# A change to a kernel

A Trainium2 kernel in Tile for eight cores. Each change is traced through the code before it is run; then its result is given, and at the end why.

## The inputs

From the reference program:

~~~python
D_MODEL = 1024
BATCH = 1
SEQ = 512
DEPTH = 2
HEAD_DIM = 64
MIX_WIDTH = D_MODEL
FOURIER_WIDTH = MIX_WIDTH // 2
N_HEADS = (MIX_WIDTH - FOURIER_WIDTH) // HEAD_DIM
N_KV_HEADS = 2
KV_GROUP = N_HEADS // N_KV_HEADS
WINDOW = 128
BLOCK = 128
ROPE_THETA = 10000.0
D_FF = 2816
CONV_WIDTH = 3
EPS = 1e-6
Q_COLS = N_HEADS * HEAD_DIM
KV_COLS = N_KV_HEADS * HEAD_DIM
IN_COLS = FOURIER_WIDTH + Q_COLS + 2 * KV_COLS
kernel_name = "hybrid_fourier_swa_convffn_encoder"
_drawn_inputs = setup_float32
def setup_float32(seed: int = 0) -> dict:
    key = jax.random.key(0)
    ks = jax.random.split(key, 16)
    f32 = jnp.float32
    res_scale = (2.0 * DEPTH) ** -0.5
    def nrm(k, shape, scale):
        return jax.random.normal(k, shape, f32) * scale
    return {
        "x": nrm(ks[0], (BATCH, SEQ, D_MODEL), 1.0),
        "norm1": 1.0 + nrm(ks[1], (DEPTH, D_MODEL), 0.02),
        "w_in": nrm(ks[2], (DEPTH, D_MODEL, IN_COLS), D_MODEL ** -0.5),
        "w_fourier": nrm(ks[3], (DEPTH, FOURIER_WIDTH, FOURIER_WIDTH), FOURIER_WIDTH ** -0.5),
        "b_fourier": nrm(ks[4], (DEPTH, FOURIER_WIDTH), 0.02),
        "q_norm": 1.0 + nrm(ks[5], (DEPTH, HEAD_DIM), 0.02),
        "k_norm": 1.0 + nrm(ks[6], (DEPTH, HEAD_DIM), 0.02),
        "sink": nrm(ks[7], (DEPTH, N_HEADS), 0.5),
        "g_fourier_out": 1.0 + nrm(ks[8], (DEPTH, FOURIER_WIDTH), 0.02),
        "g_attn_out": 1.0 + nrm(ks[9], (DEPTH, Q_COLS), 0.02),
        "w_o": nrm(ks[10], (DEPTH, MIX_WIDTH, D_MODEL), MIX_WIDTH ** -0.5 * res_scale),
        "norm2": 1.0 + nrm(ks[11], (DEPTH, D_MODEL), 0.02),
        "w_up": nrm(ks[12], (DEPTH, D_MODEL, 2 * D_FF), D_MODEL ** -0.5),
        "conv_w": nrm(ks[13], (DEPTH, CONV_WIDTH, 2 * D_FF), CONV_WIDTH ** -0.5),
        "conv_b": nrm(ks[14], (DEPTH, 2 * D_FF), 0.02),
        "w_down": nrm(ks[15], (DEPTH, D_FF, D_MODEL), D_FF ** -0.5 * res_scale),
    }
def setup_float32(seed=0):
    import zlib
    import numpy as np
    out = dict(_drawn_inputs(seed))
    spreads = {}
    factors = {'norm1': 3.169,
     'b_fourier': 3.3,
     'q_norm': 6.724,
     'k_norm': 7.362,
     'sink': 8.0,
     'g_fourier_out': 6.714,
     'g_attn_out': 5.834,
     'norm2': 5.515,
     'conv_b': 5.217}
    for name, (base, spread) in spreads.items():
        noise = np.random.default_rng([zlib.crc32(name.encode()), seed]).standard_normal(out[name].shape)
        drawn = base * np.exp(spread * noise) if base else spread * noise
        out[name] = __import__('jax').numpy.asarray(drawn.astype(out[name].dtype))
    for name, factor in factors.items():
        out[name] = (out[name] * factor).astype(out[name].dtype)
    return out
def setup_inputs():
    return {k: jnp.asarray(v).astype(jnp.bfloat16) for k, v in setup_float32(0).items()}
~~~

## The kernel

This version passes the check below. Lines that stand in the diff are not repeated here, as marked.

~~~python
import numpy as np
import ml_dtypes
import concourse.bass as bass
from concourse import mybir
# ... lines 5 to 10 stand in the diff
GROUPS = [list(range(8))]
NEG = -60000.0
def input_shard_spec():
    return {"w_down": (None, ALL, None)}
def _tok(r, f):
    return 32 * r + f if f < 32 else 256 + 32 * r + (f - 32)
def _consts():
    bf = ml_dtypes.bfloat16
    n = 512
    own = np.array([[_tok(r, f) for f in range(64)] for r in range(8)])
    gtok = np.array([[[_tok(r, 4 * p + g) for g in range(4)] for p in range(16)] for r in range(8)]).reshape(128, 4)
    idx = np.arange(n)
    ang = 2.0 * np.pi * ((idx[:, None] * idx[None, :]) % n) / n
    C = np.cos(ang) / np.sqrt(n)
    S = np.sin(ang) / np.sqrt(n)
    dft = np.stack([C, -S], 0).reshape(2, 4, 128, n).transpose(2, 0, 1, 3)
    seq = np.zeros((8, 128, 4, 2, 64), np.float32)
    for r in range(8):
        seq[r, :, :, 0, :] = C[gtok][:, :, own[r]]
        seq[r, :, :, 1, :] = S[gtok][:, :, own[r]]
    d = 64
    inv = 1.0 / (10000.0 ** (np.arange(0, d, 2, dtype=np.float32) / d))
    a = own[:, None, :].astype(np.float32) * inv[None, :, None]
    cos = np.cos(a)
    sin = np.sin(a)
    cos64 = np.concatenate([cos, cos], 1)
    sin64 = np.concatenate([-sin, sin], 1)
    rope = np.stack([np.concatenate([cos64, cos64], 1), np.concatenate([sin64, sin64], 1)], 2)
    natural = own.reshape(-1)
    maskT = np.where(np.abs(own[:, :, None] - natural[None, None, :]) <= 128, 0.0, NEG)
    perm = np.zeros((128, 128))
    for i in range(128):
        j = i + 32 if (i % 64) < 32 else i - 32
        perm[j, i] = 1.0
    blk = np.zeros((128, 128))
# ... lines 46 to 65 stand in the diff
    K = {k: nc.inline_tensor(v, name="cst_" + k) for k, v in _consts().items()}
    out = outs[0]
    pid = nc.sync.partition_id()
    from contextlib import ExitStack
    with ExitStack() as st:
        cp = st.enter_context(tc.sbuf_pool(name="const", bufs=1))
        wp = st.enter_context(tc.sbuf_pool(name="wts", bufs=1))
        ap = st.enter_context(tc.sbuf_pool(name="act", bufs=1))
        tp = st.enter_context(tc.sbuf_pool(name="tmp", bufs=1))
        tq = st.enter_context(tc.sbuf_pool(name="tmp2", bufs=2))
        ps = st.enter_context(tc.psum_pool(name="ps", bufs=2))
# ... lines 77 to 125 stand in the diff
                    in_=ins["w_o"][l, 512 + 256 * hh:768 + 256 * hh, :].rearrange("(i d) c -> d i c", d=64))
        def load_ffn(l):
            wu_ = ins["w_up"][l].rearrange("(k p) f -> p k f", p=128)
            for gv in range(2):
                dma(out=W[l]["up"][:, :, gv, :], in_=wu_[:, :, bass.ds(pid * 352 + 2816 * gv, 352)])
# ... lines 131 to 225 stand in the diff
            s = next(semi)
            inc = cc.remote_dma_broadcast_einops(dst, src, remote_sem=s, **kw)
# ... lines 228 to 283 stand in the diff
                    nc.tensor.matmul(psz[:, c, :], uvg[l][:, g, 128 * c:128 * c + 128], seq[:, g, :],
                                     start=(g == 0), stop=(g == 3))
            zt = tp.tile([128, 4, 128], BF, name="zt")
            nc.scalar.copy(zt[:], psz[:])
            psf = psum([128, 4, 64], F32, "b")
            for m in range(4):
                for c in range(4):
                    for cs in range(2):
                        nc.tensor.matmul(psf[:, m, :], dft[:, cs, c, 128 * m:128 * m + 128],
                                         zt[:, c, 64 * cs:64 * cs + 64], start=(c == 0 and cs == 0),
                                         stop=(c == 3 and cs == 1))
            fb = tp.tile([128, 4, 64], BF, name="fb")
# ... lines 296 to 305 stand in the diff
                for c in range(4):
                    nc.tensor.matmul(pso[:, m, :], w["of"][:, c, 128 * m:128 * m + 128], yfn[:, c, :],
                                     start=(c == 0), stop=(c == 3))
            xf = ap.tile([128, 8, 64], F32, name="xf")
            nc.vector.tensor_tensor(xf[:], xT[:], pso[:], ALU.add)
            mx = tp.tile([128, 4], F32, name="mx")
            mb = tp.tile([128, 4], BF, name="mb")
            D = tp.tile([128, 4, 128], BF, name="D")
            for hh in range(2):
# ... lines 315 to 321 stand in the diff
            nc.vector.tensor_tensor(D[:], eye.unsqueeze(1).to_broadcast([128, 4, 128]),
# ... lines 323 to 354 stand in the diff
                for c in range(4):
                    nc.tensor.matmul(pso[:, m, :], w["oa"][:, c, 128 * m:128 * m + 128], yan[:, c, :],
                                     start=(c == 0), stop=(c == 3))
# ... lines 358 to 365 stand in the diff
            for j in range(3):
                sz = 128 if j < 2 else 96
                cv = []
                for gv in range(2):
                    pu = psum([128, 512])
# ... lines 371 to 383 stand in the diff
                nc.scalar.activation(sg[0:sz, :], cv[0][0:sz, :], ACTF.Silu)
# ... lines 385 to 390 stand in the diff
                    sz = 128 if j < 2 else 96
                    nc.tensor.matmul(pd[:], w["dn"][0:sz, j, 128 * m:128 * m + 128], acts[j][0:sz, :],
                                     start=(j == 0), stop=(j == 2))
                dst = dp[l][:].rearrange("p s m (h f) -> p m h s f", h=2)[:, m]
                src = pd[:].rearrange("p (h s f) -> p h s f", h=2, s=8)
                if m % 2:
                    nc.vector.tensor_copy(dst, src)
                else:
                    nc.scalar.copy(dst, src)
            bcast(dg[l][:], dp[l][:].rearrange("p s m f -> p s (m f)"), rearrange="R p S c -> S p R c")
            px = psum([128, 512])
            for r in range(8):
                nc.tensor.matmul(px[:], eye, dg[l][:, r, :], start=(r == 0), stop=(r == 7))
            xT = ap.tile([128, 8, 64], F32, name=f"xT{l + 1}")
            nc.vector.tensor_tensor(xT[:], x2[:], px[:].rearrange("p (a b) -> p a b", a=8), ALU.add)
        xb = ap.tile([128, 8, 64], BF, name="xb")
        nc.vector.tensor_copy(xb[:], xT[:])
        po = psum([64, 1024], BF)
        for k in range(8):
            nc.tensor.transpose(po[:, 128 * k:128 * k + 128], xb[:, k, :], eye)
        ob = ap.tile([64, 1024], BF, name="ob")
        nc.vector.tensor_copy(ob[:], po[:])
        bcast(og, ob[:], repeat="R p (a c) -> S (a p) R c", sizes={"a": 2})
        for h in range(2):
            for a in range(2):
                nc.sync.dma_start(out=out[0, 256 * h:256 * h + 256, 512 * a:512 * a + 512].rearrange("(r f) c -> f r c", f=32),
                                  in_=og[64 * a + 32 * h:64 * a + 32 * h + 32, :, :])
~~~

## The check

Each version is built for the chip and then run in the instruction-level simulator with its race detector on. The run must end, and the outputs must be finite and agree with the reference within bounds. A version can fail by a data race, a semaphore race, a deadlock, NaN or inf, wrong values, a read of memory that it has not written, or a refusal by the build. The simulator fills memory that was never written with NaN and refuses most reads of bytes that still belong to an earlier tile. Tile gives a tile its slot at its first write; tiles of one tag take their slots in the order in which the code first writes them, while other ready work may be reordered; a deadlock over slots is found when the kernel is built.

## Change 1, to the kernel above

~~~diff
--- before.py
+++ after.py
@@ -5,6 +5,7 @@
 BF = mybir.dt.bfloat16
 HF = mybir.dt.float16
 F32 = mybir.dt.float32
+I32 = mybir.dt.int32
 ACTF = mybir.ActivationFunctionType
 ALU = mybir.AluOpType
 ALL = ("core_a", "core_b", "hbm")
@@ -46,20 +47,34 @@
     blk[:64, :64] = 1.0 / 64
     blk[64:, 64:] = 1.0 / 64
     eye = np.eye(128)
-    E0 = np.zeros((128, 128))
-    E0[:, 64:] = 1.0
-    E1 = np.zeros((128, 128))
-    E1[:, :64] = 1.0
-    mats = np.stack([eye, perm, blk, np.full((128, 128), 1.0), np.full((128, 128), 1.0 / 1024),
-                     np.full((128, 128), 1.0 / 512), E0, E1], 1)
-    irep = 60000.0 * np.tile(np.eye(64), (1, 4))
+    dup = np.zeros((128, 128))
+    swp = np.zeros((128, 128))
+    epsm = np.zeros((128, 128), np.float32)
+    hi = np.float32(ml_dtypes.bfloat16(1e-6))
+    epsm[0, :] = hi
+    epsm[1, :] = 1e-6 - hi
+    for i in range(128):
+        dup[i % 64, i] = 1.0
+        swp[(i % 64 + 32) % 64, i] = 1.0
+    mats = np.stack([eye, np.full((128, 128), 1.0 / 1024), epsm, perm, blk, np.full((128, 128), 1.0),
+                     np.full((128, 128), 1.0 / 512), dup, swp], 1)
+    sel = np.zeros((128, 5, 128), np.float32)
+    bck = np.zeros((128, 5, 128), np.float32)
+    for j in range(5):
+        for hh in range(2):
+            sel[64 * hh:64 * hh + 64, j, 2 * j + hh] = 1.0 / 64
+            bck[2 * j + hh, j, 64 * hh:64 * hh + 64] = 1.0
+    irep = np.zeros((128, 2, 256), np.float32)
+    irep[64:, 0] = 60000.0 * np.tile(np.eye(64), (1, 4))
+    irep[:64, 1] = irep[64:, 0]
     return {
         "dft": dft.reshape(128, -1).astype(bf),
         "seq": seq.reshape(8 * 128, 512).astype(bf),
         "rope": rope.reshape(8 * 128, 128).astype(np.float32),
         "maskT": maskT.reshape(8 * 64, 512).astype(np.float16),
         "mats": mats.reshape(128, -1).astype(bf),
-        "irep": irep.astype(np.float16),
+        "irep": irep.reshape(128, -1).astype(np.float16),
+        "selb": np.concatenate([sel, bck], 1).reshape(128, -1).astype(np.float16),
     }
 def kernel(tc, ins, outs):
     nc = tc.nc
@@ -77,49 +92,41 @@
         def ct(shape, dt, name):
             return cp.tile(shape, dt, name=name)
         dma = nc.sync.dma_start
+        mats = ct([128, 9, 128], BF, "mats")
+        md = K["mats"][:, :].rearrange("p (a b) -> p a b", b=128)
+        nc.scalar.dma_start(out=mats[:, 0:3, :], in_=md[:, 0:3, :])
+        eye, one1k, epsm, perm, blk64, one1, one512, dupm, swpm = [mats[:, i, :] for i in range(9)]
+        prow1 = ct([16, 128], BF, "prow1")
+        nc.scalar.dma_start(out=prow1[:], in_=ins["norm1"][:, :].rearrange("l (k p) -> (l k) p", p=128))
         xr = ct([64, 1024], BF, "xr")
         x2d = ins["x"][0]
         for h in range(2):
             dma(out=xr[32 * h:32 * h + 32, :], in_=x2d[bass.ds(pid * 32 + 256 * h, 32), :])
-        mats = ct([128, 8, 128], BF, "mats")
-        dma(out=mats[:].rearrange("p a b -> p (a b)"), in_=K["mats"][:, :])
-        eye, perm, blk64, one1, one1k, one512, E0, E1 = [mats[:, i, :] for i in range(8)]
         prow = ct([128, 128], BF, "prow")
-        nc.vector.memset(prow[:], 0.0)
-        dma(out=prow[0:16, :], in_=ins["norm1"][:, :].rearrange("l (k p) -> (l k) p", p=128))
-        dma(out=prow[16:32, :], in_=ins["norm2"][:, :].rearrange("l (k p) -> (l k) p", p=128))
-        dma(out=prow[32:40, :], in_=ins["g_fourier_out"][:, :].rearrange("l (k p) -> (l k) p", p=128))
-        for l in range(2):
-            for hh in range(2):
-                dma(out=prow[40 + 4 * l:44 + 4 * l, 64 * hh:64 * hh + 64],
-                    in_=ins["g_attn_out"][l, 256 * hh:256 * hh + 256].rearrange("(i d) -> i d", d=64))
-        for l in range(2):
-            for qi, nm in enumerate(("q_norm", "k_norm")):
-                r0 = 48 + l * 4 + qi * 2
-                src = ins[nm][l:l + 1, :]
-                for hh in range(2):
-                    dma(out=prow[r0:r0 + 1, 64 * hh:64 * hh + 64], in_=src)
-                    dma(out=prow[r0 + 1:r0 + 2, 64 * hh:64 * hh + 32], in_=src[:, 32:64])
-                    dma(out=prow[r0 + 1:r0 + 2, 64 * hh + 32:64 * hh + 64], in_=src[:, 0:32])
+        nc.gpsimd.memset(prow[:], 0.0)
         W = [{}, {}]
         for l in range(2):
             W[l]["up"] = wp.tile([128, 8, 2, 352], BF, name=f"wup{l}")
             W[l]["dn"] = wp.tile([128, 3, 1024], BF, name=f"wdn{l}")
-        def load_in(l):
+        def load_kvq(l):
             W[l]["kv"] = wp.tile([128, 8, 256], BF, name="wkv")
-            W[l]["u"] = wp.tile([128, 8, 512], BF, name="wu")
             W[l]["q"] = wp.tile([128, 8, 512], BF, name="wq")
             wi = ins["w_in"][l].rearrange("(k p) c -> p k c", p=128)
             dma(out=W[l]["kv"][:], in_=wi[:, :, 1024:1280])
-            dma(out=W[l]["u"][:], in_=wi[:, :, 0:512])
             dma(out=W[l]["q"][:], in_=wi[:, :, 512:1024])
-        def load_mid(l):
+        def load_u(l):
+            W[l]["u"] = wp.tile([128, 8, 512], BF, name="wu")
+            dma(out=W[l]["u"][:], in_=ins["w_in"][l].rearrange("(k p) c -> p k c", p=128)[:, :, 0:512])
+        bfp = [ct([128, 512], BF, f"bfp{l}") for l in range(2)]
+        for l in range(2):
+            nc.gpsimd.memset(bfp[l][:], 0.0)
+        def load_f(l):
             W[l]["f"] = wp.tile([128, 4, 512], BF, name="wf")
+            dma(out=W[l]["f"][:], in_=ins["w_fourier"][l].rearrange("(k p) c -> p k c", p=128))
+            dma(out=bfp[l][0:1, :], in_=ins["b_fourier"][l:l + 1, :])
+        def load_o(l):
             W[l]["of"] = wp.tile([128, 4, 1024], BF, name="wof")
             W[l]["oa"] = wp.tile([128, 4, 1024], BF, name="woa")
-            W[l]["bf"] = wp.tile([1, 512], BF, name="bfr")
-            dma(out=W[l]["f"][:], in_=ins["w_fourier"][l].rearrange("(k p) c -> p k c", p=128))
-            dma(out=W[l]["bf"][:], in_=ins["b_fourier"][l:l + 1, :])
             dma(out=W[l]["of"][:], in_=ins["w_o"][l, 0:512, :].rearrange("(k p) c -> p k c", p=128))
             for hh in range(2):
                 dma(out=W[l]["oa"][64 * hh:64 * hh + 64],
@@ -131,95 +138,131 @@
             wd_ = ins["w_down"][l]
             dma(out=W[l]["dn"][:, 0:2, :], in_=wd_[0:256, :].rearrange("(j p) c -> p j c", p=128))
             dma(out=W[l]["dn"][0:96, 2, :], in_=wd_[256:352, :])
-        load_in(0)
+        load_kvq(0)
+        dma(out=mats[:, 3:9, :], in_=md[:, 3:9, :])
+        selb = ct([128, 10, 128], HF, "selb")
+        dma(out=selb[:].rearrange("p a b -> p (a b)"), in_=K["selb"][:, :])
+        dma(out=prow[48:50, 0:64], in_=ins["q_norm"][:, :])
+        dma(out=prow[50:52, 0:64], in_=ins["k_norm"][:, :])
         rope = ct([128, 2, 64], F32, "rope")
         dma(out=rope[:].rearrange("p a b -> p (a b)"), in_=K["rope"][bass.ds(pid * 128, 128), :])
+        load_u(0)
+        kkt = ct([128, 2, 2, 512], HF, "kkt")
+        kk = [[kkt[:, l, hh, :] for hh in range(2)] for l in range(2)]
+        qq = ct([128, 2, 4, 64], HF, "qq")
         seq = ct([128, 4, 128], BF, "seq")
         dma(out=seq[:].rearrange("p a b -> p (a b)"), in_=K["seq"][bass.ds(pid * 128, 128), :])
-        kk, qq = [], []
-        for l in range(2):
-            kk.append([ct([128, 512], HF, f"kk{l}{hh}") for hh in range(2)])
-        qq = [ct([128, 4, 64], HF, f"qq{hh}") for hh in range(2)]
+        dma(out=qq[:].rearrange("p h a b -> p (h a b)"), in_=K["irep"][:, :])
         for hh in range(2):
             o = slice(64 - 64 * hh, 128 - 64 * hh)
-            dma(out=qq[hh][o].rearrange("p a b -> p (a b)"), in_=K["irep"][:, :])
             for l in range(2):
-                dma(out=kk[l][hh][o], in_=K["maskT"][bass.ds(pid * 64, 64), :])
+                dma(out=kkt[o, l, hh, :], in_=K["maskT"][bass.ds(pid * 64, 64), :])
         dft = ct([128, 2, 4, 512], BF, "dft")
         dma(out=dft[:].rearrange("p a b c -> p (a b c)"), in_=K["dft"][:, :])
+        load_f(0)
+        dma(out=prow[32:40, :], in_=ins["g_fourier_out"][:, :].rearrange("l (k p) -> (l k) p", p=128))
         sinkb = ct([128, 16], BF, "sinkb")
+        sk = ins["sink"].tensor if hasattr(ins["sink"], "tensor") else ins["sink"]
         for i2 in range(2):
-            dma(out=sinkb[64 * i2:64 * i2 + 64, 0:8],
-                in_=ins["sink"][:, :].rearrange("l (hp i) -> i (l hp)", i=2)[i2:i2 + 1, :].to_broadcast([64, 8])
-                if False else bass.AP(tensor=ins["sink"].tensor if hasattr(ins["sink"], "tensor") else ins["sink"],
-                                      offset=i2, ap=[[0, 64], [2, 8]]))
-        load_mid(0)
-        crow = ct([128, 128], BF, "crow")
-        nc.vector.memset(crow[:], 0.0)
+            dma(out=sinkb[64 * i2:64 * i2 + 64, 0:8], in_=bass.AP(tensor=sk, offset=i2, ap=[[0, 64], [2, 8]]))
+        load_o(0)
         for l in range(2):
-            for gv in range(2):
-                for j in range(3):
-                    sz = 128 if j < 2 else 96
-                    r0 = ((l * 2 + gv) * 3 + j) * 4
-                    c0 = pid * 352 + (2816 * gv + 128 * j)
-                    dma(out=crow[r0:r0 + 3, 0:sz], in_=ins["conv_w"][l][:, bass.ds(c0, sz)])
-                    dma(out=crow[r0 + 3:r0 + 4, 0:sz], in_=ins["conv_b"][l:l + 1, bass.ds(c0, sz)])
+            for hh in range(2):
+                dma(out=prow[40 + 4 * l:44 + 4 * l, 64 * hh:64 * hh + 64],
+                    in_=ins["g_attn_out"][l, 256 * hh:256 * hh + 256].rearrange("(i d) -> i d", d=64))
+        dma(out=prow[16:32, :], in_=ins["norm2"][:, :].rearrange("l (k p) -> (l k) p", p=128))
+        crow = ct([8, 2, 352], BF, "crow")
+        dma(out=crow[0:6], in_=ins["conv_w"][:, :, :].rearrange("l t (g c) -> (l t) g c", g=2)[:, :, bass.ds(pid * 352, 352)])
+        dma(out=crow[6:8], in_=ins["conv_b"][:, :].rearrange("l (g c) -> l g c", g=2)[:, :, bass.ds(pid * 352, 352)])
         load_ffn(0)
         load_ffn(1)
-        epst = ct([128, 1], F32, "epst")
-        nc.vector.memset(epst[:], 1e-6)
-        ones1 = ct([1, 64], BF, "ones1")
-        nc.vector.memset(ones1[:], 1.0)
+        ones64 = ct([128, 64], BF, "ones64")
+        nc.vector.memset(ones64[:], 1.0)
+        dum = ct([128, 4], F32, "dum")
+        selb_eye = ct([128, 128], HF, "eyh")
+        nc.gpsimd.tensor_copy(selb_eye[:], eye)
         def psum(shape, dt=F32, tag="a"):
             return ps.tile(shape, dt, name="p" + tag, tag=tag)
         xT = ap.tile([128, 8, 64], F32, name="xT0")
+        pn_ = psum([128, 16], BF, "s")
+        nc.tensor.transpose(pn_[:], prow1[:], eye[0:16, 0:16])
+        par1 = ct([128, 16], F32, "par1")
+        nc.vector.tensor_copy(par1[:], pn_[:])
         pt = psum([128, 8, 64], BF)
         for k in range(8):
             nc.tensor.transpose(pt[:, k, :], xr[:, 128 * k:128 * k + 128], eye[0:64, 0:64])
         nc.vector.tensor_copy(xT[:], pt[:])
+        sinkf = ct([128, 8], F32, "sinkf")
         par = ct([128, 128], F32, "par")
-        pp_ = psum([128, 128], BF)
-        nc.tensor.transpose(pp_[:], prow[:], eye)
-        nc.vector.tensor_copy(par[:], pp_[:])
-        cpar = ct([128, 128], F32, "cpar")
-        pc_ = psum([128, 128], BF)
-        nc.tensor.transpose(pc_[:], crow[:], eye)
-        nc.vector.tensor_copy(cpar[:], pc_[:])
-        sinkf = ct([128, 8], F32, "sinkf")
-        nc.vector.tensor_copy(sinkf[:], sinkb[:, 0:8])
+        cpar = ct([128, 6, 8], F32, "cpar")
         ctab = ct([128, 2, 2, 2, 64], F32, "ctab")
-        for l in range(2):
-            for qi in range(2):
-                c0 = 48 + l * 4 + qi * 2
-                for cs in range(2):
-                    nc.vector.tensor_scalar(ctab[:, l, qi, cs, :], rope[:, cs, :], par[:, c0 + cs:c0 + cs + 1],
-                                            0.125 if qi == 0 else 1.0, ALU.mult, ALU.mult)
-        def rstd(pss, w, name):
-            lnv = tp.tile([128, w], F32, name="ln_" + name)
-            nc.scalar.activation(lnv[:], pss, ACTF.Ln, bias=epst[:, 0:1])
-            rs = tp.tile([128, w], F32, name="rs_" + name)
-            nc.scalar.activation(rs[:], lnv[:], ACTF.Exp, scale=-0.5)
-            return rs
-        def norm(src, nk, ones, g, hname):
+        def params_qk():
+            parq = ct([128, 128], BF, "parq")
+            pp_ = psum([128, 128], BF, "r")
+            nc.tensor.transpose(pp_[0:64, 0:32], prow[32:64, 0:64], eye[32:64, 32:64])
+            nc.scalar.copy(parq[0:64, 0:32], pp_[0:64, 0:32])
+            pq_ = psum([128, 2, 4], F32, "s")
+            for a_ in range(2):
+                nc.tensor.matmul(pq_[:, a_, :], (dupm, swpm)[a_][0:64, :], parq[0:64, 16:20], start=True, stop=True)
+            gq = ct([128, 2, 4], F32, "gq")
+            nc.scalar.copy(gq[:], pq_[:])
+            for l in range(2):
+                for qi in range(2):
+                    for cs in range(2):
+                        nc.gpsimd.tensor_scalar(ctab[:, l, qi, cs, :], rope[:, cs, :],
+                                                gq[:, cs, 2 * qi + l:2 * qi + l + 1],
+                                                0.125 if qi == 0 else 1.0, ALU.mult, ALU.mult)
+        def params_rest():
+            nc.gpsimd.tensor_copy(sinkf[:], sinkb[:, 0:8])
+            pp_ = psum([128, 128], BF, "r")
+            nc.tensor.transpose(pp_[:], prow[:], eye)
+            nc.scalar.copy(par[:], pp_[:])
+        def params_conv():
+            pc_ = psum([128, 6, 8], BF, "r")
+            for gv in range(2):
+                for j in range(3):
+                    sz = 128 if j < 2 else 96
+                    nc.tensor.transpose(pc_[0:sz, 3 * gv + j, :], crow[:, gv, 128 * j:128 * j + sz], eye[0:8, 0:8])
+            nc.scalar.copy(cpar[:], pc_[:])
+        def newton(pss, out_dt, name):
+            v = tp.tile([128, 64], F32, name="nv_" + name)
+            y = tp.tile([128, 64], F32, name="ny_" + name)
+            z = tp.tile([128, 64], out_dt, name="nz_" + name)
+            t = tp.tile([128, 64], F32, name="nt_" + name)
+            V = nc.vector
+            V.tensor_scalar(y[:].bitcast(I32), pss.bitcast(I32), -0.5, 1597463007.0, ALU.mult, ALU.add)
+            for it in range(2):
+                V.tensor_tensor(t[:], y[:], y[:], ALU.mult)
+                V.scalar_tensor_tensor(t[:], t[:], -0.5, pss, ALU.mult, ALU.mult)
+                V.scalar_tensor_tensor((z if it else y)[:], t[:], 1.5, y[:], ALU.add, ALU.mult)
+            return z
+        def norm(src, nk, ones, g, hname, sil=False):
             sq = tp.tile([128, nk, 64], BF, name="sq" + str(nk))
-            nc.scalar.activation(sq[:], src, ACTF.Square)
             pss = psum([128, 64], F32, "s")
+            nc.tensor.matmul(pss[:], epsm, ones64[:], start=True, stop=False)
+            hk = nk // 2
+            for e in range(2):
+                nc.scalar.activation(sq[:, hk * e:hk * e + hk], src[:, hk * e:hk * e + hk], ACTF.Square)
             for k in range(nk):
-                nc.tensor.matmul(pss[:], ones, sq[:, k, :], start=(k == 0), stop=(k == nk - 1))
+                nc.tensor.matmul(pss[:], ones, sq[:, k, :], start=False, stop=(k == nk - 1))
+            if sil:
+                nc.scalar.activation(dum[:, 0:1], sq[:, nk - 1, 0:1], ACTF.Silu)
             xg = tp.tile([128, nk, 64], F32, name="xg" + str(nk))
             nc.vector.tensor_tensor(xg[:], src, g.unsqueeze(2).to_broadcast([128, nk, 64]), ALU.mult)
-            rs = rstd(pss[:], 64, "n")
+            rs = newton(pss[:], F32, "n")
             h = ap.tile([128, nk, 64], HF, name=hname)
-            nc.vector.tensor_tensor(h[:], xg[:], rs[:].unsqueeze(1).to_broadcast([128, nk, 64]), ALU.mult)
+            for e in range(2):
+                sl = slice(hk * e, hk * e + hk)
+                nc.vector.tensor_tensor(h[:, sl], xg[:, sl], rs[:].unsqueeze(1).to_broadcast([128, hk, 64]), ALU.mult)
             return h
-        uvs = [ap.tile([64, 704], BF, name=f"uvs{l}") for l in range(2)]
-        uvg = [ap.tile([128, 4, 704], BF, name=f"uvg{l}") for l in range(2)]
+        uvs = [ap.tile([64, 642], BF, name=f"uvs{l}") for l in range(2)]
+        uvg = [ap.tile([128, 4, 642], BF, name=f"uvg{l}") for l in range(2)]
         ks = [ap.tile([128, 64], HF, name=f"ks{l}") for l in range(2)]
         hg = [ap.tile([128, 8, 8, 64], HF, name=f"hg{l}") for l in range(2)]
         dp = [ap.tile([128, 8, 8, 64], BF, name="dp")] * 2
         dg = [ap.tile([128, 8, 512], BF, name=f"dg{l}") for l in range(2)]
         og = dg[0][:]
-        shared = [t[:] for l in range(2) for t in (uvg[l], kk[l][0], kk[l][1], hg[l], dg[l])]
+        shared = [t for l in range(2) for t in (uvg[l][:], kk[l][0], kk[l][1], hg[l][:], dg[l][:])]
         cc = st.enter_context(tc.collective(replica_groups=GROUPS, shared_outs=shared, sems=11))
         semi = iter(cc.sems)
         def bcast(dst, src, **kw):
@@ -228,56 +271,66 @@
             cc.wait_inc(s, inc, acquire=[dst])
         for l in range(2):
             w = W[l]
-            nc.vector.memset(uvs[l][:, 576:640], 1.0)
-            h = norm(xT[:], 8, one1k, par[:, 8 * l:8 * l + 8], "h1")
-            def qk_chain(psx, n, qi, dst):
-                kb = tp.tile([128, n, 64], HF, name=f"kb{n}")
-                nc.vector.tensor_copy(kb[:], psx[:])
-                sq = tp.tile([128, n, 64], BF, name=f"ksq{n}")
-                nc.scalar.activation(sq[:], psx[:], ACTF.Square)
-                prot = psum([128, n, 64], F32, "r")
-                nc.tensor.matmul(prot[:].rearrange("p a b -> p (a b)"), perm, kb[:].rearrange("p a b -> p (a b)"),
-                                 start=True, stop=True)
-                pss = psum([128, n, 64], F32, "s")
-                nc.tensor.matmul(pss[:].rearrange("p a b -> p (a b)"), blk64, sq[:].rearrange("p a b -> p (a b)"),
-                                 start=True, stop=True)
-                rs = rstd(pss[:].rearrange("p a b -> p (a b)"), n * 64, f"qk{n}")
-                t1 = tp.tile([128, n, 64], F32, name=f"t1_{n}")
-                t2 = tp.tile([128, n, 64], F32, name=f"t2_{n}")
-                cb = [ctab[:, l, qi, cs, :].unsqueeze(1).to_broadcast([128, n, 64]) for cs in range(2)]
-                nc.vector.tensor_tensor(t1[:], psx[:], cb[0], ALU.mult)
-                nc.vector.tensor_tensor(t2[:], prot[:], cb[1], ALU.mult)
-                nc.vector.tensor_tensor(t1[:], t1[:], t2[:], ALU.add)
-                for dap, h0, h1 in dst:
-                    nc.vector.tensor_tensor(dap, t1[h0:h1].rearrange("p a b -> p (a b)"), rs[h0:h1], ALU.mult)
-            psk = psum([128, 1, 64])
+            uv65 = uvs[l][:, 512:642].rearrange("t (h c) -> t h c", h=2)
+            nc.gpsimd.memset(uv65[:, :, 64:65], 1.0)
+            h = norm(xT[:], 8, one1k, par1[:, 8 * l:8 * l + 8], "h1")
+            if l == 0:
+                params_qk()
+            psqk = psum([128, 5, 64])
             for k in range(8):
-                nc.tensor.matmul(psk[:, 0, :], w["kv"][:, k, 0:128], h[:, k, :], start=(k == 0), stop=(k == 7))
+                nc.tensor.matmul(psqk[:, 4, :], w["kv"][:, k, 0:128], h[:, k, :], start=(k == 0), stop=(k == 7))
+            for i in range(4):
+                for hh in range(2):
+                    c0 = 256 * hh + 64 * i
+                    for k in range(8):
+                        nc.tensor.matmul(psqk[64 * hh:64 * hh + 64, i, :], w["q"][:, k, c0:c0 + 64],
+                                         h[:, k, :], start=(k == 0), stop=(k == 7))
+            kb = tp.tile([128, 5, 64], HF, name="kb")
+            nc.scalar.copy(kb[:], psqk[:])
+            sq5 = tp.tile([128, 5, 64], HF, name="sq5")
+            nc.scalar.activation(sq5[:], psqk[:], ACTF.Square)
+            psv = psum([64, 2, 64], F32, "b")
+            for k in range(8):
+                nc.tensor.matmul(psv[:].rearrange("t a b -> t (a b)"), h[:, k, :], w["kv"][:, k, 128:256],
+                                 start=(k == 0), stop=(k == 7))
             psu = psum([64, 512], F32, "b")
             for k in range(8):
                 nc.tensor.matmul(psu[:], h[:, k, :], w["u"][:, k, :], start=(k == 0), stop=(k == 7))
-            psv = psum([64, 128], F32, "b")
-            for k in range(8):
-                nc.tensor.matmul(psv[:], h[:, k, :], w["kv"][:, k, 128:256], start=(k == 0), stop=(k == 7))
-            nc.vector.tensor_copy(uvs[l][:, 0:512], psu[:])
-            nc.vector.tensor_copy(uvs[l][:, 512:576], psv[:, 0:64])
-            nc.vector.tensor_copy(uvs[l][:, 640:704], psv[:, 64:128])
-            bcast(uvg[l][:], uvs[l][:], repeat="R (p g) c -> S (R p) g c", sizes={"g": 4})
-            qk_chain(psk, 1, 1, [(ks[l][:], 0, 128)])
-            for hh in range(2):
-                hs = slice(64 * hh, 64 * hh + 64)
-                bcast(kk[l][hh][hs, :].rearrange("p (r f) -> p r f", r=8), ks[l][hs, :], repeat="R p f -> S p R f")
-            psq = psum([128, 4, 64])
-            for i in range(4):
-                for hh in range(2):
-                    for k in range(8):
-                        nc.tensor.matmul(psq[64 * hh:64 * hh + 64, i, :],
-                                         w["q"][:, k, 64 * (i + 4 * hh):64 * (i + 4 * hh) + 64], h[:, k, :],
-                                         start=(k == 0), stop=(k == 7))
-            qk_chain(psq, 4, 0, [(qq[hh][64 * hh:64 * hh + 64].rearrange("p a b -> p (a b)"), 64 * hh, 64 * hh + 64)
-                                 for hh in range(2)])
+            pss = psum([128, 64], F32, "s")
+            nc.tensor.matmul(pss[:], epsm, ones64[:], start=True, stop=False)
+            for i in range(5):
+                nc.tensor.matmul(pss[:], selb[:, i, :], sq5[:, i, :], start=False, stop=(i == 4))
+            prot = psum([128, 5, 64], F32, "r")
+            nc.tensor.matmul(prot[:].rearrange("p a b -> p (a b)"), perm, kb[:].rearrange("p a b -> p (a b)"),
+                             start=True, stop=True)
+            rqk = newton(pss[:], HF, "qk")
+            pbk = psum([128, 5, 64], F32, "s")
+            for i in (4, 0, 1, 2, 3):
+                nc.tensor.matmul(pbk[:, i, :], selb[:, 5 + i, :], rqk[:], start=True, stop=True)
+            t1 = tp.tile([128, 5, 64], F32, name="t1")
+            t2 = tp.tile([128, 5, 64], F32, name="t2")
+            for qi, sl, n in ((1, slice(4, 5), 1), (0, slice(0, 4), 4)):
+                cb = [ctab[:, l, qi, cs, :].unsqueeze(1).to_broadcast([128, n, 64]) for cs in range(2)]
+                nc.vector.tensor_tensor(t1[:, sl], kb[:, sl], cb[0], ALU.mult)
+                nc.vector.tensor_tensor(t2[:, sl], prot[:, sl], cb[1], ALU.mult)
+                nc.vector.tensor_tensor(t1[:, sl], t1[:, sl], t2[:, sl], ALU.add)
+                if qi == 1:
+                    nc.vector.tensor_tensor(ks[l][:], t1[:, 4, :], pbk[:, 4, :], ALU.mult)
+                    for hh in range(2):
+                        hs = slice(64 * hh, 64 * hh + 64)
+                        bcast(kk[l][hh][hs, :].rearrange("p (r f) -> p r f", r=8), ks[l][hs, :],
+                              repeat="R p f -> S p R f")
+                    nc.scalar.copy(uv65[:, :, 0:64], psv[:])
+                    nc.scalar.copy(uvs[l][:, 0:256], psu[:, 0:256])
+                    nc.vector.tensor_copy(uvs[l][:, 256:512], psu[:, 256:512])
+                    bcast(uvg[l][:], uvs[l][:], repeat="R (p g) c -> S (R p) g c", sizes={"g": 4})
+                else:
+                    for hh in range(2):
+                        hs = slice(64 * hh, 64 * hh + 64)
+                        nc.vector.tensor_tensor(qq[hs, hh], t1[hs, sl], pbk[hs, sl], ALU.mult)
             if l == 0:
-                load_in(1)
+                load_kvq(1)
+                load_u(1)
             psz = psum([128, 4, 128], F32, "b")
             for c in range(4):
                 for g in range(4):
@@ -296,10 +349,12 @@
             nc.scalar.copy(fb[:], psf[:])
             psy = psum([128, 4, 64], F32, "b")
             for m in range(4):
-                nc.tensor.matmul(psy[:, m, :], w["bf"][0:1, 128 * m:128 * m + 128], ones1[:], start=True, stop=False)
+                nc.tensor.matmul(psy[:, m, :], bfp[l][:, 128 * m:128 * m + 128], ones64[:], start=True, stop=False)
                 for c in range(4):
                     nc.tensor.matmul(psy[:, m, :], w["f"][:, c, 128 * m:128 * m + 128], fb[:, c, :],
                                      start=False, stop=(c == 3))
+            if l == 0:
+                params_rest()
             yfn = norm(psy[:], 4, one512, par[:, 32 + 4 * l:36 + 4 * l], "yfn")
             pso = psum([128, 8, 64], F32, "b")
             for m in range(8):
@@ -315,7 +370,7 @@
                 for p in range(2):
                     ix = 2 * hh + p
                     pS = psum([128, 512])
-                    nc.tensor.matmul(pS[:], qq[hh][:, 2 * p:2 * p + 2, :], kk[l][hh][:], start=True, stop=True)
+                    nc.tensor.matmul(pS[:], qq[:, hh, 2 * p:2 * p + 2, :], kk[l][hh], start=True, stop=True)
                     nc.vector.tensor_reduce(mx[:, ix:ix + 1], pS[:], mybir.AxisListType.X, ALU.max)
             nc.vector.tensor_tensor(mx[:], mx[:], sinkf[:, 4 * l:4 * l + 4], ALU.max)
             nc.vector.tensor_scalar(mb[:], mx[:], -1.0, None, ALU.mult)
@@ -323,32 +378,32 @@
                                     mb[:].unsqueeze(2).to_broadcast([128, 4, 128]), ALU.mult)
             es = tp.tile([128, 4], F32, name="es")
             nc.vector.tensor_tensor(es[:], sinkf[:, 4 * l:4 * l + 4], mb[:], ALU.add)
-            esb = tp.tile([128, 4], BF, name="esb")
-            nc.scalar.activation(esb[:], es[:], ACTF.Exp)
-            D2 = tp.tile([128, 4, 128], BF, name="D2")
-            nc.vector.tensor_tensor(D2[:], eye.unsqueeze(1).to_broadcast([128, 4, 128]),
-                                    esb[:].unsqueeze(2).to_broadcast([128, 4, 128]), ALU.mult)
+            nc.scalar.activation(es[:], es[:], ACTF.Exp)
             PT = [tp.tile([128, 512], BF, name=f"PT{g}") for g in range(4)]
             for g in range(4):
                 pT = psum([128, 512], F32, "a")
-                nc.tensor.matmul(pT[:], one1, D[:].rearrange("p a b -> p (a b)"), start=True, stop=False)
                 for hh in range(2):
                     nc.tensor.matmul(pT[:, 256 * hh:256 * hh + 256],
-                                     kk[l][hh][:].rearrange("p (q g) -> p g q", g=4)[:, g],
-                                     qq[hh][:].rearrange("p a b -> p (a b)"), start=False, stop=(hh == 1))
+                                     kk[l][hh].rearrange("p (q g) -> p g q", g=4)[:, g],
+                                     qq[:, hh].rearrange("p a b -> p (a b)"), start=(hh == 0), stop=False)
+                nc.tensor.matmul(pT[:], one1, D[:].rearrange("p a b -> p (a b)"), start=False, stop=True)
                 nc.scalar.activation(PT[g][:], pT[:], ACTF.Exp)
-            ya = tp.tile([128, 4, 64], F32, name="ya")
+            pY = psum([128, 2, 2, 65], F32, "b")
             for hh in range(2):
-                pY = psum([128, 256], F32, "b")
-                for g in range(4):
-                    nc.tensor.matmul(pY[:], uvg[l][:, g, 512 + 64 * hh:640 + 64 * hh],
-                                     PT[g][:, 256 * hh:256 * hh + 256], start=(g == 0), stop=False)
-                nc.tensor.matmul(pY[:], E1 if hh else E0, D2[:, 2 * hh:2 * hh + 2, :], start=False, stop=True)
-                yl, yh = 64 * hh, 64 * hh + 64
-                dl = 64 - yl
-                rec = tq.tile([128, 256], F32, name="rec")
-                nc.vector.reciprocal(rec[yl:yh, :], pY[dl:dl + 64, :])
-                nc.vector.tensor_tensor(ya[yl:yh].rearrange("p a b -> p (a b)"), pY[yl:yh, :], rec[yl:yh, :], ALU.mult)
+                for p in range(2):
+                    for g in range(4):
+                        nc.tensor.matmul(pY[:, p, hh, :], PT[g][:, 256 * hh + 128 * p:256 * hh + 128 * p + 128],
+                                         uvg[l][:, g, 512 + 65 * hh:577 + 65 * hh], start=(g == 0), stop=(g == 3))
+            den = tp.tile([128, 2, 2], F32, name="den")
+            nc.vector.tensor_tensor(den[:], pY[:, :, :, 64], es[:].rearrange("q (hh p) -> q p hh", p=2), ALU.add)
+            nc.vector.reciprocal(den[:], den[:])
+            yq = tp.tile([128, 2, 2, 64], HF, name="yq")
+            nc.vector.tensor_tensor(yq[:], pY[:, :, :, 0:64], den[:].unsqueeze(3).to_broadcast([128, 2, 2, 64]), ALU.mult)
+            ya = psum([128, 4, 64], HF, "r")
+            eyh = selb_eye[:]
+            for p in range(2):
+                nc.tensor.transpose(ya[:, 2 * p:2 * p + 2, :].rearrange("p a b -> p (a b)"),
+                                    yq[:, p].rearrange("q h d -> q (h d)"), eyh)
             yan = norm(ya[:], 4, one512, par[:, 40 + 4 * l:44 + 4 * l], "yan")
             pso = psum([128, 8, 64], F32, "b")
             for m in range(8):
@@ -358,8 +413,10 @@
             x2 = ap.tile([128, 8, 64], F32, name="x2")
             nc.vector.tensor_tensor(x2[:], xf[:], pso[:], ALU.add)
             if l == 0:
-                load_mid(1)
-            h2 = norm(x2[:], 8, one1k, par[:, 16 + 8 * l:24 + 8 * l], "h2")
+                load_f(1)
+                load_o(1)
+                params_conv()
+            h2 = norm(x2[:], 8, one1k, par[:, 16 + 8 * l:24 + 8 * l], "h2", sil=True)
             bcast(hg[l][:], h2[:], repeat="R p k f -> S p R k f")
             hv = hg[l][:].rearrange("p r k (h f) -> p k h r f", h=2)
             acts = []
@@ -371,13 +428,14 @@
                     for k in range(8):
                         nc.tensor.matmul(pu[0:sz, :], w["up"][:, k, gv, 128 * j:128 * j + sz], hv[:, k],
                                          start=(k == 0), stop=(k == 7))
-                    c0 = ((l * 2 + gv) * 3 + j) * 4
+                    cp_ = cpar[0:sz, 3 * gv + j, :]
+                    ctap = [cp_[:, 3 * l + t:3 * l + t + 1] for t in range(3)]
                     t = tq.tile([128, 512], F32, name="cv%d" % gv)
-                    nc.scalar.activation(t[0:sz, :], pu[0:sz, :], ACTF.Identity, bias=cpar[0:sz, c0 + 3:c0 + 4],
-                                         scale=cpar[0:sz, c0 + 1:c0 + 2])
-                    nc.vector.scalar_tensor_tensor(t[0:sz, 1:512], pu[0:sz, 0:511], cpar[0:sz, c0:c0 + 1],
+                    nc.scalar.activation(t[0:sz, :], pu[0:sz, :], ACTF.Identity, bias=cp_[:, 6 + l:7 + l],
+                                         scale=ctap[1])
+                    nc.vector.scalar_tensor_tensor(t[0:sz, 1:512], pu[0:sz, 0:511], ctap[0],
                                                    t[0:sz, 1:512], ALU.mult, ALU.add)
-                    nc.vector.scalar_tensor_tensor(t[0:sz, 0:511], pu[0:sz, 1:512], cpar[0:sz, c0 + 2:c0 + 3],
+                    nc.vector.scalar_tensor_tensor(t[0:sz, 0:511], pu[0:sz, 1:512], ctap[2],
                                                    t[0:sz, 0:511], ALU.mult, ALU.add)
                     cv.append(t)
                 sg = tq.tile([128, 512], F32, name="sg")
@@ -385,6 +443,7 @@
                 at = tp.tile([128, 512], BF, name=f"at{j}")
                 nc.gpsimd.tensor_tensor(at[0:sz, :], sg[0:sz, :], cv[1][0:sz, :], ALU.mult)
                 acts.append(at)
+            nc.scalar.activation(dum[0:96, 1:2], sg[0:96, 0:1], ACTF.Exp)
             for m in range(8):
                 pd = psum([128, 512], F32, "b")
                 for j in range(3):
~~~

### Trace

1. The diff, hunk by hunk.
 - `I32` is added.
 - Constants: `mats` goes to 9 matrices, `irep` to [128,512], and `selb` is new.
 - Loads: `prow1` is new; memsets of `prow` and `bfp` move to gpsimd; `load_in`/`load_mid` are split into `load_kvq`, `load_u`, `load_f`, `load_o`.
 - `kk` and `qq` become slices of `kkt` and one `qq` tile; `crow` becomes [8,2,352].
 - Parameters: `params_qk`, `params_rest` and `params_conv` take PSUM tags "r" and "s"; `cpar` is [128,6,8].
 - `newton` replaces `rstd`; `norm` puts eps in by matmul; `uvs`/`uvg` shrink to 642 columns.
 - QK chain: one `psqk` [128,5,64], with `selb` for sums and broadcasts; the `kk` broadcasts come before `uvg`.
 - Attention: `pT` order changes, `pY` is [128,2,2,65], `ya` is a PSUM HF tile of tag "r".
 - FFN: conv taps are indexed through `cpar[0:sz, 3*gv+j, :]`; `dum` activations are added.

2. `mats`: the stack order eye, 1/1024, epsm, perm, blk, ones, 1/512, dup, swp matches the unpack `eye, one1k, epsm, perm, blk64, one1, one512, dupm, swpm`. DMAs write slots 0:3 and 3:9, nine in all. epsm rows 0 and 1 hold the bf16 head and tail of 1e-6, and `ones64` is all ones, so the matmul yields 1e-6 in every element.

3. `params_qk`: is `prow[32:64, 0:64]` fully written? The gpsimd memset covers all of it, and rows 48 to 51 get q_norm and k_norm for l = 0, 1. The transpose writes `pp_[0:64, 0:32]` and the copy reads just that. Rows 48 to 51 land in `parq` columns 16 to 19, which is the `16:20` read. `dupm` gives value i%64, `swpm` gives (i%64+32)%64, and `gq[:, cs, 2*qi+l]` picks the matching column. `gq` is in SBUF, so the gpsimd `tensor_scalar` has no PSUM operand. Closed.

4. `newton`: the first line reads `pss` as int32 from PSUM and computes -0.5·bits + 1597463007. VectorE computes in fp32, so the seed is rounded by at most some tens of units in a 32-bit pattern, harmless before two iterations. Each following instruction takes one PSUM input, `pss`, with `t` or `y` from SBUF. The update is y·(1.5 − 0.5·v·y²). `v` is never written or read. For "qk", rows 10 to 127 of `pss` hold only 1e-6, so `z` is about 1000, finite in HF, and `bck` multiplies it by 0.

5. QK sums: `sel` column 2j+hh averages partitions 64hh to 64hh+63 of block j; j=4 is k, columns 8 and 9. `bck` returns the same rows. `psqk` groups are sequential, each with its own `start`; a later `start` clears bits of finished groups and leaves data, as the Trainium skill's PSUM page states. The five `pbk` writes are single matmuls. `psv` and `psu` take the two "b" slots, and their readers come before `psz` in the code, so no slot cycle appears.

6. `qq`: `irep[64:,0]` fills partitions 64:128 of hh=0, and `irep[:64,1]` fills 0:64 of hh=1. The q writes go to `qq[hs, hh]`, the other halves. `kkt[o, l, hh]` takes the mask on the half complementary to the broadcast `hs`. Bytes agree. Broadcasts per layer: two kk, uvg, hg, dg; twice five plus `og` is 11, equal to `sems=11`.

7. `pT`: hh=0 has `start=True` over columns 0:256, hh=1 has `start=False` over 256:512. Does hh=1 add to stale data? The PSUM page says the first matmul clears bits over the whole 2 KiB bank, so columns 256:512 are overwritten. The `one1` matmul then adds everywhere. Closed.

8. `pY`: columns 512+65hh to 576+65hh are 64 of v and one of the memset 1.0. For hh=1 this ends at 641, inside 642. `es` index 2hh+p, rearranged to (p, hh), matches `pY[:, p, hh]`. 1040 bytes fit a bank. `yq`, `eyh` and `ya` are all HF; the two transposes fill `ya[:, 0:4, :]` over 128 partitions before `norm` reads it.

9. `bfp[l]` is zeroed, then row 0 is loaded; K=128 against `ones64` gives the bias. `load_f(1)` and `load_o(1)` stand after the last layer-0 uses of their weights.

10. `params_conv`. `crow` rows: l·3+t for weights, 6+l for biases, all 8 rows and both 352-column halves loaded. Column slices are 0:128, 128:256, 256:352. The writes are

 `nc.tensor.transpose(pc_[0:sz, 3 * gv + j, :], crow[:, gv, 128 * j:128 * j + sz], eye[0:8, 0:8])`.

 By hand: gv=0 j=0 writes partitions 0:128 of block 0; j=1 the same of block 1; j=2 has sz=96 and writes partitions 0:96 of block 2. gv=1 writes 0:128 of blocks 3 and 4, and 0:96 of block 5. Then `nc.scalar.copy(cpar[:], pc_[:])` reads all 128 partitions of all six blocks.

 Does anything write `pc_[96:128, 2, :]` and `pc_[96:128, 5, :]`? No memset of `pc_` stands in the code, and those six transposes are its only writers. Could the 96-column transpose reach the fourth quadrant? 96 is exactly three quadrants of 32, so no.

11. What lies in those bytes? "r" has two slots. First writes in code order in layer 0: `pp_` of params_qk (slot 0), `prot` (1), `pp_` of params_rest (0), `ya` (1), `pc_` (0, counting in turn). The earlier `pp_[:]` [128,128] BF wrote 256 bytes on all 128 partitions. Blocks 2 and 5 are bytes 32:48 and 80:96, inside those 256, on partitions 96 to 127. They still belong to that earlier tile. If the slots fell otherwise, the other slot's `prot` (1280 bytes) or `ya` (512 bytes) also covered them on all partitions, so the reading is of another tile's data either way.

 Does it matter that consumers read only `cpar[0:sz, ...]`? Not for the values: the j=2 taps stop at 96. But the refused access is the ScalarE read itself, before any consumer. The removed code transposed a zeroed full [128,128] `crow` into all of `pc_`, so that form left no gap.

12. Remaining places. The conv taps `3*l+t` and bias `6+l` match `crow`. `dum` reads `sg[0:96, 0:1]`, written by j=2. `params_rest` transposes all of `prow` into a full `pp_`. None fails earlier: build-time operands looked at above are legal as far as printed, and the new tiles are small.

13. Weighing: the one certain fault is the full-tile copy out of `pc_`, which happens in layer 0 on every schedule and every core, before the conv taps read `cpar`. No race, slot cycle or value error was found ahead of it. The forecast is a refusal of `nc.scalar.copy(cpar[:], pc_[:])` for reading partitions 96 to 127 of blocks 2 and 5, which `pc_` never wrote.

Verdict before the run: it reads memory that it has not written, or goes out of bounds (chance of passing: 9 in 100).

### Result

The version read memory that it had not written, or went out of bounds.

~~~text
concourse.bass_interp.WorkerFailure: Worker process crashed during simulation: 1 (exit code 1), 2 (exit code 1), 3 (exit code 1), 4 (exit code 1), 5 (exit code 1), 6 (exit code 1), 7 (exit code 1), 8 (exit code 1)
Worker 1 raised RuntimeError: Attempt to read data for psum tensor pr_692 (id: 30) accessed memory that's potentially conflicting with
- pr_370 (line 185, id: 10)
(The other workers' errors are in this exception's `raised`, and on stderr.)
~~~

## Trying a fix

Steps 10 and 11 found this fault. `pr_692` (id 30) is `pc_` of `params_conv`, the thirtieth PSUM tile in code order; `pr_370` (id 10) is layer 0's `prot`, step 11's alternative owner. Line 185 is the `psum` helper. The copy must stop at partition 96 in blocks 2 and 5.

~~~diff
--- before.py
+++ after.py
@@ -224,5 +224,8 @@
                     sz = 128 if j < 2 else 96
                     nc.tensor.transpose(pc_[0:sz, 3 * gv + j, :], crow[:, gv, 128 * j:128 * j + sz], eye[0:8, 0:8])
-            nc.scalar.copy(cpar[:], pc_[:])
+            for gv in range(2):
+                b0 = 3 * gv
+                nc.scalar.copy(cpar[:, b0:b0 + 2, :], pc_[:, b0:b0 + 2, :])
+                nc.scalar.copy(cpar[0:96, b0 + 2, :], pc_[0:96, b0 + 2, :])
         def newton(pss, out_dt, name):
             v = tp.tile([128, 64], F32, name="nv_" + name)
~~~

The four copies read exactly what the six transposes write, and the conv taps read `cpar[0:sz, ...]`, so the unwritten upper quarter of blocks 2 and 5 is never touched. No tile, slot or semaphore is added. The remaining risk is a fault first reached after this point: the layer 0 FFN with its new tap indices, layer 1, or accuracy over both layers. The indices and the broadcast count agree by hand, so a pass is likely. Chance of passing: 84 in 100.

The patched version passed the check.

The run confirms that the narrower reads pass the check, with both layers and the outputs in bounds; the patched version was not run on a chip. The patch cures the fault: the unwritten bytes of `pc_` are no longer read. It gives up only the single copy, now four ScalarE instructions. The printed code shows no other place to mend: `pp_[0:64, 0:32]` is copied exactly as written, and the `pu` reads stop at `sz`.

## Why change 1 failed

The rule comes from the stated check: most reads, this ScalarE copy among them, must not touch bytes that still belong to an earlier tile, whether or not a later instruction uses the values.

On a chip (not run) stale bits would land only in `cpar[96:128]` of blocks 2 and 5, which the taps do not read. Before the change, a zeroed [128,128] `crow` was transposed into the whole `pc_`, so the full copy had no gap.

The trace in hindsight. Step 10 decided it, by setting the 96-partition writes against the full-tile copy.

Step 11 is false on the owner. It has "`pc_` (0, counting in turn)" and says of the bytes of `params_rest`'s `pp_` that "They still belong to that earlier tile". That `pp_` is the fifteenth PSUM tile in code order and `prot` is the tenth, and the message names the tenth. The slot turn was a guess; the step's fallback did name `prot` and its 1280 bytes.

Step 4 is false where it says "Each following instruction takes one PSUM input": of the three per iteration, only the middle one reads `pss`. Step 1 is false where it says that the memset of `bfp` moves to gpsimd: `bfp` and its memset are new, and of the two only the memset of `prow` moved. Neither bears on the fault.

The first result settles that the checker refuses this read even though no consumer uses the values. The trace named no second fault, and the patched version met none.

To carry over. When a fully filled PSUM tile is replaced by one filled in pieces, some of them on fewer partitions (96 of 128 in blocks 2 and 5 here), compare the evacuating copy's partitions and blocks with the union of the writes, even if later readers stay inside it.
